# A change to a kernel

A Trainium2 kernel in raw Bass. Each change is traced through the code before it is run; then its result is given, and at the end why.

## The inputs

From the reference program:

~~~python
D_MODEL = 1024
BATCH = 1
SEQ = 256
DEPTH = 2
HEAD_DIM = 64
ROPE_THETA = 10000.0
Q_BLOCK = 128
LN_EPS = 1e-5
ALPHA = (2 * DEPTH) ** 0.25
BETA = (8 * DEPTH) ** -0.25
DIL_PATTERNS = ((128, 1), (512, 4), (2048, 16))
A_GROUPS = len(DIL_PATTERNS)
A_HEADS_PER_GROUP = 4
A_HEADS = A_GROUPS * A_HEADS_PER_GROUP
A_QKV = 3 * A_HEADS * HEAD_DIM
A_OUT = A_HEADS_PER_GROUP * HEAD_DIM
B_Q_HEADS = 8
B_KV_HEADS = 2
B_GROUP = B_Q_HEADS // B_KV_HEADS
B_Q = B_Q_HEADS * HEAD_DIM
B_KV = 3 * 2 * B_KV_HEADS * HEAD_DIM
B_GATE = 3 * B_Q_HEADS
CMP_STRIDE = 16
CMP_LEN = 2 * CMP_STRIDE
CMP_HIDDEN = 256
SLC_BLOCK = 64
SLC_TOPK = 8
WIN = 512
D_IN = A_QKV + B_Q + B_KV + B_GATE + 2 * D_MODEL
MEM_LEN = 256
X_HEADS = 4
X_DIM = X_HEADS * HEAD_DIM
D_FF = 2816
CONV_W = 3
kernel_name = 'hybrid_dilated_nsa_deepnorm_decoder'
_drawn_inputs = setup_inputs
def setup_inputs(seed: int = 0) -> dict:
    key = jax.random.key(seed)
    ks = jax.random.split(key, 23)
    D = D_MODEL
    L = DEPTH
    return {
        'x': _normal(ks[0], (BATCH, SEQ, D), 1.0),
        'mem': _normal(ks[1], (BATCH, MEM_LEN, D), 1.0),
        'w_in': _normal(ks[2], (L, D, D_IN), D ** -0.5),
        'cmp_pos': _normal(ks[3], (L, 2, CMP_LEN, HEAD_DIM), 0.02),
        'cmp_w1': _normal(ks[4], (L, 2, CMP_LEN * HEAD_DIM, CMP_HIDDEN), (CMP_LEN * HEAD_DIM) ** -0.5),
        'cmp_b1': _normal(ks[5], (L, 2, CMP_HIDDEN), 0.01),
        'cmp_w2': _normal(ks[6], (L, 2, CMP_HIDDEN, HEAD_DIM), CMP_HIDDEN ** -0.5),
        'w_branch_a': _normal(ks[7], (L, A_OUT, D), A_OUT ** -0.5),
        'w_branch_b': _normal(ks[8], (L, B_Q, D), B_Q ** -0.5),
        'w_mix_out': _normal(ks[9], (L, D, D), BETA * D ** -0.5),
        'ln1_g': 1.0 + _normal(ks[10], (L, D), 0.02),
        'ln1_b': _normal(ks[11], (L, D), 0.02),
        'w_xq': _normal(ks[12], (L, D, X_DIM), D ** -0.5),
        'w_xkv': _normal(ks[13], (L, D, 2 * X_DIM), D ** -0.5),
        'w_xo': _normal(ks[14], (L, X_DIM, D), BETA * X_DIM ** -0.5),
        'ln2_g': 1.0 + _normal(ks[15], (L, D), 0.02),
        'ln2_b': _normal(ks[16], (L, D), 0.02),
        'w_up': _normal(ks[17], (L, D, 2 * D_FF), D ** -0.5),
        'conv_w': _normal(ks[18], (L, CONV_W, 2 * D_FF), CONV_W ** -0.5),
        'conv_b': _normal(ks[19], (L, 2 * D_FF), 0.01),
        'w_down': _normal(ks[20], (L, D_FF, D), BETA * D_FF ** -0.5),
        'ln3_g': 1.0 + _normal(ks[21], (L, D), 0.02),
        'ln3_b': _normal(ks[22], (L, D), 0.02),
    }
def setup_inputs(seed=0):
    import zlib
    import numpy as np
    out = dict(_drawn_inputs(seed))
    spreads = {}
    factors = {'cmp_pos': 34.401, 'cmp_b1': 64.0, 'conv_b': 8.0}
    for name, (base, spread) in spreads.items():
        noise = np.random.default_rng([zlib.crc32(name.encode()), seed]).standard_normal(out[name].shape)
        drawn = base * np.exp(spread * noise) if base else spread * noise
        out[name] = jnp.asarray(drawn.astype(out[name].dtype))
    for name, factor in factors.items():
        out[name] = (out[name] * factor).astype(out[name].dtype)
    return out
~~~

## The kernel

This version passes the check below. Parts that the changes do not touch are left out, as marked.

~~~python
from contextlib import ExitStack
import numpy as np
import concourse.bass as bass
from concourse import mybir
F32 = mybir.dt.float32
F32R = mybir.dt.float32r
BF16 = mybir.dt.bfloat16
I32 = mybir.dt.int32
ACT = mybir.ActivationFunctionType
ALU = mybir.AluOpType
AX = mybir.AxisListType
P = 128
D = 1024
S = 256
TT = S // P
DEPTH = 2
HD = 64
KT = D // P
# ... lines 19 to 23 left out
FF = 2816
X_HEADS = 4
ALPHA = (2 * DEPTH) ** 0.25
LN_EPS = 1e-5
SCALE = HD ** -0.5
# ... lines 29 to 35 left out
RAW, SPLIT = 3, 4
Z_PLACES = (4, 5, 0, 1, "cmp", 2, 3, 6)
FF_IT = FF // 256
# ... lines 39 to 57 left out
UNITS = plan_units()
NU = len(UNITS)
UNIT_AT = {name: i for i, name in enumerate(UNITS)}
ITEMS = [("A", h, tt) for h in range(A_HPG) for tt in range(TT)]
# ... lines 62 to 64 left out
NI = len(ITEMS)
FIRST_GATE = 4
assert FIRST_GATE + 16 <= NI
Z_GROUPS = {1: ["cmp", "bq"], 2: [0], 3: [1], 4: ["hid"], 5: [2, "cmp2"], 6: ["kct"], 7: ["sw"]}
TWO = ("cmp", "bq", "hid", "sw", 0, 1, 2)
Z_T = sum(2 if kind in TWO else 1 for v in Z_GROUPS.values() for kind in v)
def groups_until(kind):
    n = 0
    for place in sorted(Z_GROUPS):
        for other in Z_GROUPS[place]:
            n += 2 if other in TWO else 1
            if other == kind:
                return n
# ... lines 78 to 85 stand in the diff
def shape_constants():
    half = HD // 2
# ... lines 88 to 94 left out
    for tt in range(TT):
# ... lines 96 to 104 left out
    for tt, at_a, at_b in ((0, B_A0, B_B0), (1, B_A1, B_B1)):
# ... lines 106 to 115 left out
def hybrid_decoder_kernel(nc, w, const_f, const_b, out):
    with ExitStack() as ctx:
        def sb(name, shape, dt=F32):
            return ctx.enter_context(nc.sbuf_tensor(name, shape, dt))
        def sem(name):
            return ctx.enter_context(nc.semaphore(name))
# ... lines 122 to 125 left out
        hT_hi = sb("hT_hi", [P, KT, S], F32R)
        hT_lo = sb("hT_lo", [P, KT, S], F32R)
        memT_hi = sb("memT_hi", [P, KT, S], F32R)
        memT_lo = sb("memT_lo", [P, KT, S], F32R)
# ... lines 130 to 139 left out
        xstat = sb("xstat", [P, 4, 8])
        lnst = sb("lnst", [P, TT, 2, 6])
        lnmv = sb("lnmv", [P, TT, 2])
        lnv = sb("lnv", [P, TT, 8])
# ... lines 144 to 148 left out
            return at
        arena_0 = arena("arena_0", 8192)
# ... lines 151 to 156 stand in the diff
        rope_a = arena_1("rope_a", [P, TT, 512], 8192)
        rope_b = arena_1("rope_b", [P, TT, 512], 12288)
        xv = arena_1("xv", [P, 2, S], 0)
        probT = arena_1("probT", [P, 2, 768], 3072)
# ... lines 161 to 164 left out
        arena_2 = arena("arena_2", 16384)
# ... lines 166 to 173 left out
        xqT = arena_2("xqT", [P, 2, S], 0)
        xprob = arena_2("xprob", [P, 2, 512], 2048)
# ... lines 176 to 181 stand in the diff
        qkT = arena_3("qkT", [P, 12, S], 0)
# ... lines 183 to 192 left out
        xkT = sb("xkT", [P, 2, S])
        ps = ctx.enter_context(nc.psum_tensor("ps", [P, 8, 512], F32))
        flat = ps[:, :, :].rearrange("p b n -> p (b n)")
        ident = cf[:, F_ID:F_ID + P]
# ... lines 197 to 203 stand in the diff
        unit_used = sem("unit_used")
        gb_loaded = sem("gb_loaded")
        prm_loaded = sem("prm_loaded")
        prm_turned = sem("prm_turned")
        ptab_ready = sem("ptab_ready")
        z_evac = sem("z_evac")
        zt_turned = sem("zt_turned")
        zt_evac = sem("zt_evac")
        roped = sem("roped")
# ... lines 213 to 223 left out
        pv_done = sem("pv_done")
# ... lines 225 to 231 left out
        hT_turned = sem("hT_turned")
        hT_hi_ready = sem("hT_hi_ready")
# ... lines 234 to 239 stand in the diff
        x_exp = sem("x_exp")
        x_turned = sem("x_turned")
        x_probT = sem("x_probT")
        x_pv = sem("x_pv")
        x_evac = sem("x_evac")
        xoT_done = sem("xoT_done")
        xoT_hi_ready = sem("xoT_hi_ready")
        xoT_lo_ready = sem("xoT_lo_ready")
# ... lines 248 to 301 left out
        TURNED, OUT = 6 * 512, 7 * 512 + 256
# ... lines 303 to 322 stand in the diff
        def _(pool):
            pool.memset(hid[:, :, :, :, :], 0.0).then_inc(hid_zeroed, 1)
            for layer in range(DEPTH):
                if layer:
                    pool.wait_ge(x_evac, layer * PER["x"])
# ... lines 328 to 337 left out
                for k, (g, b) in enumerate((("ln1_g", "ln1_b"), ("ln2_g", "ln2_b"), ("ln3_g", "ln3_b"))):
# ... lines 339 to 345 stand in the diff
        def _(act):
            done = [0]
            def split_through(n):
                while done[0] <= n and done[0] < DEPTH * NU:
                    k = done[0]
                    act.wait_ge(raw_loaded[k % RAW], 16 * (k // RAW + 1))
                    if k >= SPLIT:
                        act.wait_ge(unit_used, k - SPLIT + 1)
                    size = KT * N_BG if UNITS[k % NU] == ("bg",) else UNIT
                    act.copy(w_hi[:, k % SPLIT, 0:size], raw[:, k % RAW, 0:size]).then_inc(hi_split, 1)
                    done[0] += 1
            def ahead(layer, name):
                split_through(layer * NU + UNIT_AT[name] + SPLIT - 1)
            def used(layer, name):
                act.wait_ge(unit_used, layer * NU + UNIT_AT[name] + 1)
            def hT_high(group, bank, dst, tile0, tt, scale=1.0):
                act.wait_ge(hT_turned, group + 1)
# ... lines 363 to 379 stand in the diff
                act.wait_ge(prm_turned, layer + 1)
                act.copy(ptab[:, :], ps[:, 4, 0:T_END]).then_inc(ptab_ready, 1)
                group = [0]
                def turn_evac(place):
                    for kind in Z_GROUPS.get(place, ()):
                        for tt in range(TT if kind in TWO else 1):
                            act.wait_ge(zt_turned, zt + group[0] + 1)
# ... lines 387 to 418 left out
                for place, c in enumerate(Z_PLACES):
# ... lines 420 to 445 left out
                    else:
                        for tt in range(TT):
                            src = pair[:, tt, :].rearrange("p (b v n) -> p b v n", b=2, v=2)
                            act.copy(st[:, tt, 0:256].rearrange("p (b n) -> p b n", b=2), src[:, :, 0, :])
# ... lines 450 to 455 stand in the diff
                ahead(layer, ("bg",))
                used(layer, ("bg",))
                act.activation(bgt[:, :, :], ps[:, 0:2, 0:N_BG], ACT.Tanh, scale=0.5).then_inc(z_evac, 1)
# ... lines 459 to 478 left out
                for i in range(NI):
# ... lines 480 to 487 left out
                    elif i < FIRST_GATE + 16:
# ... lines 489 to 491 left out
                        if q % 4 == 3:
                            used(layer, ("gate", q // 4, 1))
                            act.activation(gates[:, q // 4, :, :], ps[:, 0:2, :], ACT.Tanh, scale=0.5).then_inc(z_evac, 1)
                ahead(layer, ("wa",))
                for g in range(3):
                    act.wait_ge(yT_done, layer * PER["yt"] + g + 1)
                    act.copy(yT_hi[:, 2 * g:2 * g + 2, :], ps[:, 4 + g, :].rearrange("p (t n) -> p t n", t=2)).then_inc(yT_hi_ready, 1)
                ahead(layer, ("wb", 0))
                ahead(layer, ("wb", 1))
# ... lines 501 to 514 stand in the diff
                        act.wait_ge(x_turned, n - 1)
                    for p in (0, 1):
                        last = act.activation(xprob[:, x % 2, p * S:(p + 1) * S], ps[:, 2 * (x % 2) + p, 0:S], ACT.Exp,
# ... lines 518 to 527 stand in the diff
                        ahead(layer, (name, it))
                        used(layer, (name, it))
# ... lines 530 to 544 left out
                    if it >= 2:
                        used(layer, ("down", it - 2))
# ... lines 547 to 553 stand in the diff
            steps = [0]
            rope_count = [0]
            def step(ins):
                steps[0] += 1
                ins.then_inc(dve_step, 1)
            def settle():
                dve.wait_ge(dve_step, steps[0])
            def split_through(n):
                while done[0] <= n and done[0] < DEPTH * NU:
                    k = done[0]
                    dve.wait_ge(hi_split, k + 1)
                    size = KT * N_BG if UNITS[k % NU] == ("bg",) else UNIT
                    dve.tensor_tensor(w_lo[:, k % SPLIT, 0:size], raw[:, k % RAW, 0:size],
                                      w_hi[:, k % SPLIT, 0:size].bitcast(F32), ALU.subtract).then_inc(lo_split, 1)
                    done[0] += 1
            def ahead(layer, name):
                split_through(layer * NU + UNIT_AT[name] + SPLIT - 1)
            def hT_low(group, bank, hi, lo, tile0, tt, scale=None):
                cols = slice(tt * P, (tt + 1) * P)
                high = hi[:, tile0:tile0 + 4, cols].bitcast(F32)
                src = ps[:, bank, :].rearrange("p (t n) -> p t n", n=P)
                dve.wait_ge(hT_hi_ready, group + 1)
                if scale is None:
                    last = dve.tensor_tensor(lo[:, tile0:tile0 + 4, cols], src, high, ALU.subtract)
                else:
# ... lines 579 to 629 stand in the diff
                zt = layer * PER["zt"]
                def rope(place, n_heads):
                    dve.wait_ge(z_evac, base + place + 1)
                    if rope_count[0]:
                        dve.wait_ge(roped, rope_count[0])
# ... lines 635 to 656 left out
                for place, c in enumerate(Z_PLACES):
# ... lines 658 to 662 left out
                    if place == 2:
                        dve.wait_ge(ptab_ready, layer + 1)
                        dve.wait_ge(zt_evac, zt + groups_until("cmp"))
                        for kv in (0, 1):
                            for g in range(BKV_HEADS):
                                src = xT2[:, 2 * kv + g, :].rearrange("p (n j a) -> p j n a", a=2, j=8)
                                for up in (0, 1):
                                    pos = ptab[:, T_POS + 16 * kv + 8 * up:T_POS + 16 * kv + 8 * (up + 1)]
                                    last = dve.tensor_tensor(
                                        blkf[:, kv, 8 * up:8 * (up + 1), NBLK * g:NBLK * (g + 1)],
                                        src[:, :, up:up + NBLK, 0],
                                        pos.unsqueeze(2).to_broadcast([P, 8, NBLK]), ALU.add)
# ... lines 675 to 680 stand in the diff
                                          blkf[:, :, :, :].rearrange("p v j n -> p (v j n)"),
                                          blk_hi[:, :, :, :].rearrange("p v j n -> p (v j n)").bitcast(F32),
                                          ALU.subtract).then_inc(blk_lo_ready, 1)
                    if place == 6:
                        dve.wait_ge(zt_evac, zt + groups_until("cmp2"))
# ... lines 686 to 799 left out
                for n in (0, 1):
                    dve.wait_ge(unit_used, layer * NU + UNIT_AT[("wb", n)] + 1)
# ... lines 802 to 805 left out
                    dve.tensor_tensor(gates[:, n, :, :], gates[:, n, :, :], gates[:, 2 + n, :, :], ALU.add).then_inc(merged, 1)
# ... lines 807 to 849 stand in the diff
                    for ag, name in enumerate(("ua", "ug")):
# ... lines 851 to 867 left out
                    dve.tensor_tensor(hidf[:, :, :], gelu_a[:, :, :], conv_y[:, it % 2, 1, :, :], ALU.mult).then_inc(hidf_ready, 1)
# ... lines 869 to 871 left out
                    dve.wait_ge(hidf_ready, fn + 1)
# ... lines 873 to 879 stand in the diff
                pe.matmul(dst, s_hi, m_hi, start=start, stop=False, skip_group_check=True)
                pe.matmul(dst, s_hi, m_lo, start=False, stop=False, skip_group_check=True)
                return pe.matmul(dst, s_lo, m_hi, start=False, stop=stop, skip_group_check=True)
            def take(layer, name):
                n = layer * NU + UNIT_AT[name]
                pe.wait_ge(lo_split, n + 1)
                return unit_view(w_hi, n % SPLIT, name), unit_view(w_lo, n % SPLIT, name)
            def turn(group_sem, bank, sources):
                for b, src in enumerate(sources):
                    last = pe.transpose(ps[:, bank, b * P:(b + 1) * P], src, ident)
# ... lines 890 to 920 stand in the diff
                for b in (0, 1):
# ... lines 922 to 944 left out
                def z_turn(place):
                    for kind in Z_GROUPS.get(place, ()):
                        for tt in range(TT if kind in TWO else 1):
# ... lines 948 to 965 left out
                            else:
# ... lines 967 to 975 stand in the diff
                            for half in (0, 1):
                                whi, wlo = take(layer, ("cmp", kv, half))
# ... lines 978 to 1132 left out
                for tt in range(TT):
                    cols = slice(tt * P, (tt + 1) * P)
                    for n in (0, 1):
                        for half in (0, 1):
                            whi, wlo = take(layer, ("mix", n, half))
                            for kk in range(4):
                                k = 4 * half + kk
                                last = product(ps[:, 2 * tt + n, :], hT_hi[:, k, cols], hT_lo[:, k, cols],
# ... lines 1141 to 1199 stand in the diff
                    whi, wlo = take(layer, ("down", it))
                    for tt in range(TT):
                        cols = slice(tt * P, (tt + 1) * P)
# ... lines 1203 to 1211 left out
                for it in range(FF_IT):
                    for ag, name in enumerate(("ua", "ug")):
# ... lines 1214 to 1221 left out
                        last.then_inc(unit_used, 1)
                    if it:
                        down(it - 1)
# ... lines 1225 to 1231 stand in the diff
def kernel(**inputs):
# ... lines 1233 to 1243 left out
~~~

## The check

Each version is built for the chip and then run in the instruction-level simulator with its race detector on. The run must end, and the outputs must be finite and agree with the reference within bounds. A version can fail by a data race, a semaphore race, a deadlock, NaN or inf, wrong values, a read of memory that it has not written, or a refusal by the build. The simulator fills memory that was never written with NaN and refuses most reads of bytes that still belong to an earlier tile.

## Change 1, to the kernel above

~~~diff
--- before.py
+++ after.py
@@ -78,8 +78,10 @@
 STAGING_FREE = {2: groups_until("bq"), 3: groups_until("bq"), 5: groups_until(1), 7: groups_until(2)}
 ROPES_BEFORE = {"bq": 2, 0: 3, 1: 4, 2: 5, "sw": 6}
 BG_EVAC = len(Z_PLACES) + 1
-PER = dict(unit=NU, z_evac=BG_EVAC + 4, zt=Z_T, roped=6, item=NI, yt=3, ht=16, ln=6, conv=2 * FF_IT, ffn=FF_IT, x=4)
+PER = dict(unit=NU, z_evac=BG_EVAC + 4, zt=Z_T, roped=6, item=NI, yt=3, ht=16, ln=12, conv=2 * FF_IT, ffn=FF_IT, x=4)
 HT0 = 8
+def start_group(layer):
+    return HT0 + layer * PER["ht"] - 4 if layer else 0
 F_ID, F_COS, F_SIN, F_BD, F_KC, F_KS, F_END = 0, 128, 256, 384, 392, 456, 520
 B_ID, B_A0, B_A1, B_B0, B_B1, B_C, B_END = 0, 128, 512, 1280, 1408, 1664, 1696
 T_CONV, T_CB, T_POS, T_B1, T_END = 0, 132, 176, 208, 212
@@ -151,6 +153,7 @@
         gb = arena_0("gb", [P, 2, D], 0)
         prob = arena_0("prob", [P, 2, 768], 0)
         hidn = arena_0("hidn", [2 * NBLK, 2, CMP_HID], 6144)
+        mem_n = arena_0("mem_n", [P, TT, D], 0)
         arena_1 = arena("arena_1", 16384)
         staging = arena_1("staging", [P, 2, TT, 512], 0)
         const_staged = arena_1("const_staged", [P, B_END], 0)
@@ -176,6 +179,7 @@
         xo_n = arena_2("xo_n", [P, TT, S], 6144)
         xoT_hi = arena_2("xoT_hi", [P, 2, S], 8192, F32R)
         xoT_lo = arena_2("xoT_lo", [P, 2, S], 10240, F32R)
+        xq_n = arena_2("xq_n", [P, TT, S], 12288)
         hid_hi = arena_2("hid_hi", [P, 2, 2, S], 0, F32R)
         hid_lo = arena_2("hid_lo", [P, 2, 2, S], 4096, F32R)
         arena_3 = arena("arena_3", 12288 + 4096)
@@ -197,7 +201,8 @@
         identb = cb[:, B_ID:B_ID + P]
         const_loaded = sem("const_loaded")
         cb_ready = sem("cb_ready")
-        act_in_loaded = sem("act_in_loaded")
+        x_loaded = [sem(f"x_loaded{i}") for i in range(TT)]
+        mem_loaded = sem("mem_loaded")
         raw_loaded = [sem(f"raw_loaded{i}") for i in range(RAW)]
         hi_split = sem("hi_split")
         lo_split = sem("lo_split")
@@ -234,6 +239,9 @@
         hT_lo_ready = sem("hT_lo_ready")
         res_done = sem("res_done")
         ln_done = sem("ln_done")
+        xq_done = sem("xq_done")
+        xqn_ready = sem("xqn_ready")
+        xqT_done = sem("xqT_done")
         xq_ready = sem("xq_ready")
         x_scores = sem("x_scores")
         x_shift = sem("x_shift")
@@ -303,20 +311,24 @@
         block = ctx.enter_context(nc.Block())
         @block.sync
         def _(sp):
+            def load_x(tt):
+                sp.dma_start(h[:, tt, :], w["x"][0, tt * P:(tt + 1) * P, :]).then_inc(x_loaded[tt], 16)
+            load_x(0)
             sp.dma_start(cf[:, :], const_f).then_inc(const_loaded, 16)
-            sp.dma_start(h[:, :, :], w["mem"][0].rearrange("(t p) d -> p t d", p=P)).then_inc(act_in_loaded, 16)
-            sp.dma_start(const_staged[:, :], const_b).then_inc(const_loaded, 16)
             for layer in range(DEPTH):
                 for u, name in enumerate(UNITS):
                     n = layer * NU + u
                     if n >= RAW:
                         sp.wait_ge(lo_split, n - RAW + 1)
+                    if n == 1:
+                        load_x(1)
                     if n == 3:
-                        sp.wait_ge(hT_turned, 4)
-                        sp.dma_start(h[:, :, :], w["x"][0].rearrange("(t p) d -> p t d", p=P)).then_inc(act_in_loaded, 16)
+                        sp.dma_start(const_staged[:, :], const_b).then_inc(const_loaded, 16)
+                    if n == 4:
+                        sp.dma_start(mem_n[:, :, :], w["mem"][0].rearrange("(t p) d -> p t d", p=P)).then_inc(mem_loaded, 16)
                     sp.dma_start(unit_view(raw, n % RAW, name), unit_source(layer, name)).then_inc(raw_loaded[n % RAW], 16)
             for tt in range(TT):
-                sp.wait_ge(ln_done, DEPTH * PER["ln"] - TT + tt + 1)
+                sp.wait_ge(ln_done, DEPTH * PER["ln"] - 2 * TT + 2 * tt + 2)
                 sp.dma_start(out[0, tt * P:(tt + 1) * P, :], h[:, tt, :]).then_inc(out_stored, 16)
             sp.wait_ge(out_stored, 16 * TT)
         @block.gpsimd
@@ -339,7 +351,7 @@
                     if k == 0:
                         pool.wait_ge(probT_done, NI * (layer + 1))
                     else:
-                        pool.wait_ge(ln_done, layer * PER["ln"] + 2 * k)
+                        pool.wait_ge(ln_done, layer * PER["ln"] + 4 * k)
                     pool.dma_start(gb[:, 0, :], w[g][layer:layer + 1, :].partition_broadcast(P)).then_inc(gb_loaded, 16)
                     pool.dma_start(gb[:, 1, :], w[b][layer:layer + 1, :].partition_broadcast(P)).then_inc(gb_loaded, 16)
         @block.scalar
@@ -363,17 +375,16 @@
                 act.activation(dst[:, tile0:tile0 + 4, tt * P:(tt + 1) * P],
                                ps[:, bank, :].rearrange("p (t n) -> p t n", n=P),
                                ACT.Identity, scale=scale).then_inc(hT_hi_ready, 1)
-            def layer_norm_high(layer, k):
-                for tt in range(TT):
-                    for half in (0, 1):
-                        hT_high(HT0 + layer * PER["ht"] + 4 * (k + 1) + 2 * tt + half, 4 + 2 * tt + half, hT_hi, 4 * half, tt)
+            def layer_norm_high(layer, k, tt):
+                for half in (0, 1):
+                    hT_high(HT0 + layer * PER["ht"] + 4 * (k + 1) + 2 * tt + half, 4 + 2 * tt + half, hT_hi, 4 * half, tt)
+            split_through(0)
             for g in range(4):
-                hT_high(g, g, memT_hi, 4 * (g % 2), g // 2)
+                if g == 2:
+                    split_through(2)
+                hT_high(g, 4 + g, hT_hi, 4 * (g % 2), g // 2)
             act.wait_ge(const_loaded, 32)
             act.copy(cb[:, :], const_staged[:, :]).then_inc(cb_ready, 1)
-            split_through(2)
-            for g in range(4):
-                hT_high(4 + g, 4 + g, hT_hi, 4 * (g % 2), g // 2)
             for layer in range(DEPTH):
                 base = layer * PER["z_evac"]
                 zt = layer * PER["zt"]
@@ -450,6 +461,9 @@
                             last = act.copy(bv[:, tt, :, :], src[:, :, 1, :])
                     last.then_inc(z_evac, 1)
                     turn_evac(place - 1)
+                    if place == 1 and layer == 0:
+                        for g in range(4):
+                            hT_high(4 + g, 4 + (g + 1) % 4, memT_hi, 4 * (g % 2), g // 2)
                     if place == 2:
                         act.wait_ge(blkf_ready, 2 * (layer + 1))
                         act.copy(blk_hi[:, :, :, :], blkf[:, :, :, :]).then_inc(blk_hi_ready, 1)
@@ -501,14 +515,21 @@
                 for n in (0, 1):
                     for tt in range(TT):
                         hT_high(HT0 + layer * PER["ht"] + 2 * n + tt, 2 * n + tt, hT_hi, 4 * n, tt, scale=0.5)
-                for n in (0, 1):
-                    for half in (0, 1):
-                        ahead(layer, ("mix", n, half))
-                layer_norm_high(layer, 0)
-                ahead(layer, ("xq",))
-                used(layer, ("xq",))
-                act.copy(xqT[:, :, :], ps[:, 0, :].rearrange("p (t n) -> p t n", t=2)).then_inc(xq_ready, 1)
-                for x in range(4):
+                for n, half in ((0, 0), (0, 1), (1, 0)):
+                    ahead(layer, ("mix", n, half))
+                layer_norm_high(layer, 0, 0)
+                ahead(layer, ("mix", 1, 1))
+                def queries(tt):
+                    n = layer * TT + tt
+                    if tt == 0:
+                        act.wait_ge(xq_done, layer + 1)
+                    else:
+                        used(layer, ("xq",))
+                    act.copy(xq_n[:, tt, :], ps[:, 4 + 2 * tt, 0:S]).then_inc(xqn_ready, 1)
+                    act.wait_ge(xqT_done, n + 1)
+                    act.copy(xqT[:, :, tt * P:(tt + 1) * P],
+                             ps[:, 5 + 2 * tt, 0:S].rearrange("p (t n) -> p t n", t=2)).then_inc(xq_ready, 1)
+                def x_exponentials(x):
                     n = layer * PER["x"] + x
                     act.wait_ge(x_shift, n + 1)
                     if x >= 2:
@@ -518,10 +539,21 @@
                                               scale=SCALE, bias=xstat[:, 1, 2 * x + p:2 * x + p + 1],
                                               accum_out=xstat[:, 2, 2 * x + p:2 * x + p + 1])
                     last.then_inc(x_exp, 1)
-                act.wait_ge(xoT_done, layer + 1)
-                act.copy(xoT_hi[:, :, :], ps[:, 1, :].rearrange("p (t n) -> p t n", t=2)).then_inc(xoT_hi_ready, 1)
+                queries(0)
+                ahead(layer, ("xq",))
+                x_exponentials(0)
+                layer_norm_high(layer, 0, 1)
+                x_exponentials(1)
+                queries(1)
+                x_exponentials(2)
+                x_exponentials(3)
+                for tt in range(TT):
+                    act.wait_ge(xoT_done, layer * TT + tt + 1)
+                    act.copy(xoT_hi[:, :, tt * P:(tt + 1) * P],
+                             ps[:, 4 * tt, 0:S].rearrange("p (t n) -> p t n", t=2)).then_inc(xoT_hi_ready, 1)
                 ahead(layer, ("xo",))
-                layer_norm_high(layer, 1)
+                for tt in range(TT):
+                    layer_norm_high(layer, 1, tt)
                 for it in range(FF_IT):
                     cn, fn = layer * PER["conv"] + 2 * it, layer * PER["ffn"] + it
                     for ag, name in enumerate(("ua", "ug")):
@@ -547,7 +579,9 @@
                     act.copy(hid_hi[:, it % 2, :, :], hidf[:, :, :]).then_inc(hid_hi_ready, 1)
                 ahead(layer, ("down", FF_IT - 1))
                 if layer < DEPTH - 1:
-                    layer_norm_high(layer, 2)
+                    layer_norm_high(layer, 2, 0)
+                    split_through(NU * (layer + 1) + SPLIT - 1)
+                    layer_norm_high(layer, 2, 1)
         @block.vector
         def _(dve):
             done = [0]
@@ -579,51 +613,53 @@
                     last = dve.scalar_tensor_tensor(out=lo[:, tile0:tile0 + 4, cols], in0=src, scalar=scale, in1=high,
                                                     op0=ALU.mult, op1=ALU.subtract)
                 last.then_inc(hT_lo_ready, 1)
-            def layer_norm(layer, k, last_unit):
-                for tt in range(TT):
-                    if tt == 0:
-                        dve.wait_ge(res_done, 3 * layer + k + 1)
-                    else:
-                        dve.wait_ge(unit_used, layer * NU + UNIT_AT[last_unit] + 1)
-                    ht = h[:, tt, :]
-                    step(dve.scalar_tensor_tensor(out=ht, in0=ht, scalar=ALPHA, in1=flat[:, 1024 * tt:1024 * (tt + 1)],
-                                                  op0=ALU.mult, op1=ALU.add))
+            def layer_norm(layer, k, tt, last_unit, between=None):
+                if tt == 0:
+                    dve.wait_ge(res_done, 3 * layer + k + 1)
+                else:
+                    dve.wait_ge(unit_used, layer * NU + UNIT_AT[last_unit] + 1)
+                for c in (0, 1):
+                    cols = slice(512 * c, 512 * (c + 1))
+                    step(dve.scalar_tensor_tensor(out=h[:, tt, cols], in0=h[:, tt, cols], scalar=ALPHA,
+                                                  in1=ps[:, 2 * tt + c, :], op0=ALU.mult, op1=ALU.add))
+                settle()
+                for c in (0, 1):
+                    step(dve.bn_stats(lnst[:, tt, c, :], h[:, tt, 512 * c:512 * (c + 1)]))
+                settle()
+                step(dve.bn_aggr(lnmv[:, tt, :], lnst[:, tt, :, :].rearrange("p a b -> p (a b)")))
+                if between:
+                    between()
+                settle()
+                dve.wait_ge(gb_loaded, 32 * (3 * layer + k + 1))
+                for c in (0, 1):
+                    cols = slice(512 * c, 512 * (c + 1))
+                    step(dve.scalar_tensor_tensor(out=h[:, tt, cols], in0=h[:, tt, cols], scalar=lnmv[:, tt, 0:1],
+                                                  in1=gb[:, 0, cols], op0=ALU.subtract, op1=ALU.mult))
+                v, r, a, b = (lnv[:, tt, i:i + 1] for i in range(4))
+                step(dve.tensor_scalar(v, lnmv[:, tt, 1:2], LN_EPS, None, ALU.add))
+                step(dve.tensor_scalar(b, lnmv[:, tt, 1:2], LN_EPS, -0.5, ALU.add, ALU.mult))
+                settle()
+                step(dve.tensor_scalar(a.bitcast(I32), v.bitcast(I32), 1, None, ALU.logical_shift_right))
+                settle()
+                step(dve.tensor_scalar(r.bitcast(I32), a.bitcast(I32), -1.0, float(0x5F3759DF), ALU.mult, ALU.add))
+                settle()
+                for _ in range(3):
+                    step(dve.scalar_tensor_tensor(out=a, in0=r, scalar=b, in1=r, op0=ALU.mult, op1=ALU.mult))
                     settle()
-                    for c in (0, 1):
-                        step(dve.bn_stats(lnst[:, tt, c, :], h[:, tt, 512 * c:512 * (c + 1)]))
+                    step(dve.scalar_tensor_tensor(out=r, in0=a, scalar=1.5, in1=r, op0=ALU.add, op1=ALU.mult))
                     settle()
-                    step(dve.bn_aggr(lnmv[:, tt, :], lnst[:, tt, :, :].rearrange("p a b -> p (a b)")))
-                    settle()
-                    v, r, a, b = (lnv[:, tt, i:i + 1] for i in range(4))
-                    step(dve.tensor_scalar(v, lnmv[:, tt, 1:2], LN_EPS, None, ALU.add))
-                    settle()
-                    step(dve.tensor_scalar(a.bitcast(I32), v.bitcast(I32), 1, None, ALU.logical_shift_right))
-                    settle()
-                    step(dve.tensor_scalar(r.bitcast(I32), a.bitcast(I32), -1.0, float(0x5F3759DF), ALU.mult, ALU.add))
-                    settle()
-                    for _ in range(3):
-                        step(dve.scalar_tensor_tensor(out=a, in0=r, scalar=v, in1=r, op0=ALU.mult, op1=ALU.mult))
-                        settle()
-                        step(dve.tensor_scalar(b, a, -0.5, 1.5, ALU.mult, ALU.add))
-                        settle()
-                        step(dve.tensor_tensor(r, r, b, ALU.mult))
-                        settle()
-                    step(dve.tensor_scalar(ht, ht, lnmv[:, tt, 0:1], r, ALU.subtract, ALU.mult))
-                    settle()
-                    dve.wait_ge(gb_loaded, 32 * (3 * layer + k + 1))
-                    step(dve.tensor_tensor(ht, ht, gb[:, 0, :], ALU.mult))
-                    settle()
-                    dve.tensor_tensor(ht, ht, gb[:, 1, :], ALU.add).then_inc(ln_done, 1)
-                if k == 2 and layer == DEPTH - 1:
-                    return
-                for tt in range(TT):
-                    for half in (0, 1):
-                        hT_low(HT0 + layer * PER["ht"] + 4 * (k + 1) + 2 * tt + half, 4 + 2 * tt + half, hT_hi, hT_lo, 4 * half, tt)
+                for c in (0, 1):
+                    cols = slice(512 * c, 512 * (c + 1))
+                    dve.scalar_tensor_tensor(out=h[:, tt, cols], in0=h[:, tt, cols], scalar=r,
+                                             in1=gb[:, 1, cols], op0=ALU.mult, op1=ALU.add).then_inc(ln_done, 1)
+            def layer_norm_low(layer, k, tt):
+                for half in (0, 1):
+                    hT_low(HT0 + layer * PER["ht"] + 4 * (k + 1) + 2 * tt + half, 4 + 2 * tt + half, hT_hi, hT_lo, 4 * half, tt)
+            split_through(0)
             for g in range(4):
-                hT_low(g, g, memT_hi, memT_lo, 4 * (g % 2), g // 2)
-            split_through(2)
-            for g in range(4):
-                hT_low(4 + g, 4 + g, hT_hi, hT_lo, 4 * (g % 2), g // 2)
+                if g == 2:
+                    split_through(2)
+                hT_low(g, 4 + g, hT_hi, hT_lo, 4 * (g % 2), g // 2)
             dve.wait_ge(const_loaded, 32)
             for layer in range(DEPTH):
                 base = layer * PER["z_evac"]
@@ -675,6 +711,9 @@
                             last.then_inc(blkf_ready, 1)
                     if c != 3:
                         rope(place, 8 if c < 3 else 4)
+                    if place == 1 and layer == 0:
+                        for g in range(4):
+                            hT_low(4 + g, 4 + (g + 1) % 4, memT_hi, memT_lo, 4 * (g % 2), g // 2)
                     if place == 2:
                         dve.wait_ge(blk_hi_ready, layer + 1)
                         dve.tensor_tensor(blk_lo[:, :, :, :].rearrange("p v j n -> p (v j n)"),
@@ -807,43 +846,62 @@
                 for n in (0, 1):
                     for tt in range(TT):
                         hT_low(HT0 + layer * PER["ht"] + 2 * n + tt, 2 * n + tt, hT_hi, hT_lo, 4 * n, tt, scale=0.5)
-                for n in (0, 1):
-                    for half in (0, 1):
-                        if (n, half) == (0, 0):
-                            ahead(layer, ("mix", n, half))
-                layer_norm(layer, 0, ("mix", 1, 1))
+                ahead(layer, ("mix", 0, 0))
+                layer_norm(layer, 0, 0, None)
+                ahead(layer, ("mix", 0, 1))
+                layer_norm_low(layer, 0, 0)
+                ahead(layer, ("mix", 1, 0))
+                layer_norm(layer, 0, 1, ("mix", 1, 1))
+                def x_maximum(x):
+                    mx, shift = xstat[:, 0, 2 * x:2 * x + 2], xstat[:, 1, 2 * x:2 * x + 2]
+                    dve.wait_ge(x_scores, layer * PER["x"] + x + 1)
+                    step(dve.reduce_max(mx, ps[:, 2 * (x % 2):2 * (x % 2) + 2, 0:S], AX.X))
+                    settle()
+                    dve.tensor_scalar(shift, mx, -SCALE, None, ALU.mult).then_inc(x_shift, 1)
+                def x_probabilities(x):
+                    n = layer * PER["x"] + x
+                    dve.wait_ge(x_exp, n + 1)
+                    step(dve.reciprocal(xstat[:, 3, 2 * x:2 * x + 2], xstat[:, 2, 2 * x:2 * x + 2]))
+                    dve.wait_ge(x_turned, n + 1)
+                    if x >= 2:
+                        dve.wait_ge(x_pv, n - 1)
+                    else:
+                        dve.wait_ge(pv_done, NI * (layer + 1))
+                    dve.tensor_copy(probT[:, x % 2, 0:512], ps[:, 4 + x % 2, :]).then_inc(x_probT, 1)
+                def x_outputs(x):
+                    tt, j = x // 2, x % 2
+                    settle()
+                    dve.wait_ge(x_pv, layer * PER["x"] + x + 1)
+                    dve.tensor_tensor(xo_n[:, tt, P * j:P * (j + 1)].rearrange("p (g d) -> p g d", d=HD),
+                                      ps[:, 6 + x % 2, 0:P].rearrange("p (g d) -> p g d", d=HD),
+                                      xstat[:, 3, 2 * x:2 * x + 2].unsqueeze(2).to_broadcast([P, 2, HD]),
+                                      ALU.mult).then_inc(x_evac, 1)
+                def xo_low(tt):
+                    dve.wait_ge(xoT_hi_ready, layer * TT + tt + 1)
+                    cols = slice(tt * P, (tt + 1) * P)
+                    dve.tensor_tensor(xoT_lo[:, :, cols], ps[:, 4 * tt, 0:S].rearrange("p (t n) -> p t n", t=2),
+                                      xoT_hi[:, :, cols].bitcast(F32), ALU.subtract).then_inc(xoT_lo_ready, 1)
+                x_maximum(0)
+                layer_norm_low(layer, 0, 1)
+                x_maximum(1)
+                x_probabilities(0)
                 ahead(layer, ("mix", 1, 1))
+                x_maximum(2)
+                x_probabilities(1)
+                x_outputs(0)
+                x_maximum(3)
                 ahead(layer, ("xq",))
-                for x in range(5):
-                    n = layer * PER["x"] + x
-                    if x < 4:
-                        tt, j = x // 2, x % 2
-                        mx, shift = xstat[:, 0, 2 * x:2 * x + 2], xstat[:, 1, 2 * x:2 * x + 2]
-                        dve.wait_ge(x_scores, n + 1)
-                        step(dve.reduce_max(mx, ps[:, 2 * (x % 2):2 * (x % 2) + 2, 0:S], AX.X))
-                        settle()
-                        dve.tensor_scalar(shift, mx, -SCALE, None, ALU.mult).then_inc(x_shift, 1)
-                        dve.wait_ge(x_exp, n + 1)
-                        step(dve.reciprocal(xstat[:, 3, 2 * x:2 * x + 2], xstat[:, 2, 2 * x:2 * x + 2]))
-                        dve.wait_ge(x_turned, n + 1)
-                        if x >= 2:
-                            dve.wait_ge(x_pv, n - 1)
-                        else:
-                            dve.wait_ge(pv_done, NI * (layer + 1))
-                        dve.tensor_copy(probT[:, x % 2, 0:512], ps[:, 4 + x % 2, :]).then_inc(x_probT, 1)
-                    if x:
-                        px = x - 1
-                        ptt, pj = px // 2, px % 2
-                        settle()
-                        dve.wait_ge(x_pv, n)
-                        dve.tensor_tensor(xo_n[:, ptt, P * pj:P * (pj + 1)].rearrange("p (g d) -> p g d", d=HD),
-                                          ps[:, 6 + px % 2, 0:P].rearrange("p (g d) -> p g d", d=HD),
-                                          xstat[:, 3, 2 * px:2 * px + 2].unsqueeze(2).to_broadcast([P, 2, HD]),
-                                          ALU.mult).then_inc(x_evac, 1)
-                dve.wait_ge(xoT_hi_ready, layer + 1)
-                dve.tensor_tensor(xoT_lo[:, :, :], ps[:, 1, :].rearrange("p (t n) -> p t n", t=2),
-                                  xoT_hi[:, :, :].bitcast(F32), ALU.subtract).then_inc(xoT_lo_ready, 1)
-                layer_norm(layer, 1, ("xo",))
+                x_probabilities(2)
+                x_outputs(1)
+                x_probabilities(3)
+                x_outputs(2)
+                xo_low(0)
+                x_outputs(3)
+                xo_low(1)
+                layer_norm(layer, 1, 0, None)
+                layer_norm(layer, 1, 1, ("xo",))
+                for tt in range(TT):
+                    layer_norm_low(layer, 1, tt)
                 ahead(layer, ("xo",))
                 for it in range(FF_IT):
                     cn, fn = layer * PER["conv"] + 2 * it, layer * PER["ffn"] + it
@@ -873,7 +931,12 @@
                     dve.tensor_tensor(hid_lo[:, it % 2, :, :], hidf[:, :, :], hid_hi[:, it % 2, :, :].bitcast(F32),
                                       ALU.subtract).then_inc(hid_lo_ready, 1)
                 ahead(layer, ("down", FF_IT - 1))
-                layer_norm(layer, 2, ("down", FF_IT - 1))
+                more = layer < DEPTH - 1
+                layer_norm(layer, 2, 0, None)
+                layer_norm(layer, 2, 1, ("down", FF_IT - 1), (lambda: layer_norm_low(layer, 2, 0)) if more else None)
+                if more:
+                    split_through(NU * (layer + 1) + SPLIT - 1)
+                    layer_norm_low(layer, 2, 1)
         @block.tensor
         def _(pe):
             def product(dst, s_hi, s_lo, m_hi, m_lo, start, stop):
@@ -890,31 +953,33 @@
                 last.then_inc(group_sem, 1)
             def turn_h(tt, half, bank):
                 turn(hT_turned, bank, [h[:, tt, 512 * half + P * b:512 * half + P * (b + 1)] for b in range(4)])
-            def layer_norm_turn(layer, k):
-                for tt in range(TT):
-                    pe.wait_ge(ln_done, layer * PER["ln"] + 2 * k + tt + 1)
-                    for half in (0, 1):
-                        turn_h(tt, half, 4 + 2 * tt + half)
-            def columns(layer, name, halves, bank0, width, k_of, k_stop):
+            def layer_norm_turn(layer, k, tt):
+                for half in (0, 1):
+                    pe.wait_ge(ln_done, layer * PER["ln"] + 4 * k + 2 * tt + half + 1)
+                    turn_h(tt, half, 4 + 2 * tt + half)
+            def columns(layer, name, halves, bank0, width, k_of, k_stop, tiles=range(TT)):
                 whi, wlo = take(layer, name)
                 for kk in halves:
                     k = k_of + kk
-                    for tt in range(TT):
+                    for tt in tiles:
                         cols = slice(tt * P, (tt + 1) * P)
                         last = product(ps[:, bank0 + tt, 0:width], hT_hi[:, k, cols], hT_lo[:, k, cols],
                                        whi[:, kk, :], wlo[:, kk, :], k == 0, k == k_stop)
                 return last
-            pe.wait_ge(const_loaded, 32)
-            for n in (0, 1):
-                pe.wait_ge(act_in_loaded, 16 * (n + 1))
-                for tt in range(TT):
+            def input_turn(layer, tt):
+                if layer:
+                    layer_norm_turn(layer - 1, 2, tt)
+                else:
+                    pe.wait_ge(x_loaded[tt], 16)
                     for half in (0, 1):
-                        turn_h(tt, half, 4 * n + 2 * tt + half)
+                        turn_h(tt, half, 4 + 2 * tt + half)
+            pe.wait_ge(const_loaded, 16)
             for layer in range(DEPTH):
                 base = layer * PER["z_evac"]
                 zt = layer * PER["zt"]
                 ht = HT0 + layer * PER["ht"]
-                pe.wait_ge(hT_lo_ready, ht)
+                input_turn(layer, 0)
+                pe.wait_ge(hT_lo_ready, start_group(layer) + 2)
                 pe.wait_ge(prm_loaded, 80 * (layer + 1))
                 for b in range(4):
                     pe.transpose(ps[:, 4, 44 * b:44 * (b + 1)], prm_c[:, b, :], ident[0:44, 0:44])
@@ -967,9 +1032,29 @@
                                 src = [staging[:, place % 2, tt, P * b:P * (b + 1)] for b in range(4)]
                             turn(zt_turned, 4 + group[0] % 4, src)
                             group[0] += 1
+                for tt in range(TT):
+                    for place, c in enumerate(Z_PLACES[:2]):
+                        for half in (0, 1):
+                            last = columns(layer, ("z", c, half), range(4), 2 * place, 512, 4 * half, 7, (tt,))
+                            if tt:
+                                last.then_inc(unit_used, 1)
+                        if tt == 0 and place == 0:
+                            input_turn(layer, 1)
+                    if tt == 0:
+                        pe.wait_ge(hT_lo_ready, start_group(layer) + 4)
+                if layer == 0:
+                    pe.wait_ge(mem_loaded, 16)
+                    for g in range(4):
+                        if g == 3:
+                            pe.wait_ge(ptab_ready, 1)
+                        turn(hT_turned, 4 + (g + 1) % 4,
+                             [mem_n[:, g // 2, 512 * (g % 2) + P * b:512 * (g % 2) + P * (b + 1)] for b in range(4)])
                 for place, c in enumerate(Z_PLACES):
-                    if place >= 2:
-                        pe.wait_ge(z_evac, base + place - 1)
+                    if place < 2:
+                        continue
+                    pe.wait_ge(z_evac, base + place - 1)
+                    if place == 2 and layer == 0:
+                        pe.wait_ge(hT_lo_ready, HT0)
                     if c == "cmp":
                         pe.wait_ge(blk_lo_ready, layer + 1)
                         for kv in (0, 1):
@@ -1141,59 +1226,85 @@
                                                whi[:, kk, :], wlo[:, kk, :], k == 0, k == 7)
                             if tt == 1:
                                 last.then_inc(unit_used, 1)
+                        if tt == 1 and n == 0:
+                            layer_norm_turn(layer, 0, 0)
                     if tt == 0:
                         last.then_inc(res_done, 1)
-                layer_norm_turn(layer, 0)
-                pe.wait_ge(hT_lo_ready, ht + 8)
-                whi, wlo = take(layer, ("xq",))
-                for j in (0, 1):
+                xn = layer * PER["x"]
+                def queries(tt):
+                    pe.wait_ge(hT_lo_ready, ht + 6 + 2 * tt)
+                    whi, wlo = take(layer, ("xq",))
+                    cols = slice(tt * P, (tt + 1) * P)
                     for k in range(KT):
-                        last = product(ps[:, 0, S * j:S * (j + 1)], whi[:, k, P * j:P * (j + 1)], wlo[:, k, P * j:P * (j + 1)],
-                                       hT_hi[:, k, :], hT_lo[:, k, :], k == 0, k == KT - 1)
-                last.then_inc(unit_used, 1)
-                pe.wait_ge(xq_ready, layer + 1)
-                for x in range(6):
-                    n = layer * PER["x"] + x
-                    if x < 4:
-                        tt, j = x // 2, x % 2
-                        if x >= 2:
-                            pe.wait_ge(x_exp, n - 1)
-                        for p in (0, 1):
-                            part = slice(HD * p, HD * (p + 1))
-                            last = pe.matmul(ps[:, 2 * (x % 2) + p, 0:S], xqT[part, j, tt * P:(tt + 1) * P],
-                                             xkT[part, j, :], start=True, stop=True, skip_group_check=True)
-                        last.then_inc(x_scores, 1)
-                    if 1 <= x < 5:
-                        px = x - 1
-                        pe.wait_ge(x_exp, n)
-                        if px >= 2:
-                            pe.wait_ge(x_probT, n - 2)
-                        turn(x_turned, 4 + px % 2, [xprob[:, px % 2, P * b:P * (b + 1)] for b in range(4)])
+                        last = product(ps[:, 4 + 2 * tt, 0:S], hT_hi[:, k, cols], hT_lo[:, k, cols],
+                                       whi[:, k, :], wlo[:, k, :], k == 0, k == KT - 1)
+                    last.then_inc(xq_done if tt == 0 else unit_used, 1)
+                def queries_turn(tt):
+                    pe.wait_ge(xqn_ready, layer * TT + tt + 1)
+                    turn(xqT_done, 5 + 2 * tt, [xq_n[:, tt, P * j:P * (j + 1)] for j in (0, 1)])
+                def x_score(x):
+                    tt, j = x // 2, x % 2
+                    pe.wait_ge(xq_ready, layer * TT + tt + 1)
                     if x >= 2:
-                        px = x - 2
-                        j = px % 2
-                        pe.wait_ge(x_probT, n - 1)
-                        if px >= 2:
-                            pe.wait_ge(x_evac, n - 3)
-                        for p in (0, 1):
-                            for kt in (0, 1):
-                                b = 2 * p + kt
-                                last = pe.matmul(ps[:, 6 + px % 2, HD * p:HD * (p + 1)], probT[:, px % 2, P * b:P * (b + 1)],
-                                                 xv[:, kt, HD * (2 * j + p):HD * (2 * j + p + 1)], start=(kt == 0),
-                                                 stop=(kt == 1), skip_group_check=True)
-                        last.then_inc(x_pv, 1)
-                pe.wait_ge(x_evac, 4 * (layer + 1))
-                turn(xoT_done, 1, [xo_n[:, tt, P * t:P * (t + 1)] for t in (0, 1) for tt in range(TT)])
-                pe.wait_ge(xoT_lo_ready, layer + 1)
-                whi, wlo = take(layer, ("xo",))
-                for tt in range(TT):
+                        pe.wait_ge(x_exp, xn + x - 1)
+                    for p in (0, 1):
+                        part = slice(HD * p, HD * (p + 1))
+                        last = pe.matmul(ps[:, 2 * (x % 2) + p, 0:S], xqT[part, j, tt * P:(tt + 1) * P],
+                                         xkT[part, j, :], start=True, stop=True, skip_group_check=True)
+                    last.then_inc(x_scores, 1)
+                def x_turn(x):
+                    pe.wait_ge(x_exp, xn + x + 1)
+                    if x >= 2:
+                        pe.wait_ge(x_probT, xn + x - 1)
+                    turn(x_turned, 4 + x % 2, [xprob[:, x % 2, P * b:P * (b + 1)] for b in range(4)])
+                def x_values(x):
+                    j = x % 2
+                    pe.wait_ge(x_probT, xn + x + 1)
+                    if x >= 2:
+                        pe.wait_ge(x_evac, xn + x - 1)
+                    for p in (0, 1):
+                        for kt in (0, 1):
+                            b = 2 * p + kt
+                            last = pe.matmul(ps[:, 6 + x % 2, HD * p:HD * (p + 1)], probT[:, x % 2, P * b:P * (b + 1)],
+                                             xv[:, kt, HD * (2 * j + p):HD * (2 * j + p + 1)], start=(kt == 0),
+                                             stop=(kt == 1), skip_group_check=True)
+                    last.then_inc(x_pv, 1)
+                def outputs_turn(tt):
+                    pe.wait_ge(x_evac, xn + 2 * tt + 2)
+                    turn(xoT_done, 4 * tt, [xo_n[:, tt, P * t:P * (t + 1)] for t in (0, 1)])
+                def output_product(tt):
+                    pe.wait_ge(xoT_lo_ready, layer * TT + tt + 1)
+                    whi, wlo = take(layer, ("xo",))
                     cols = slice(tt * P, (tt + 1) * P)
                     for n in (0, 1):
                         for k in (0, 1):
                             last = product(ps[:, 2 * tt + n, :], xoT_hi[:, k, cols], xoT_lo[:, k, cols],
                                            whi[:, k, 512 * n:512 * (n + 1)], wlo[:, k, 512 * n:512 * (n + 1)], k == 0, k == 1)
                     last.then_inc(res_done if tt == 0 else unit_used, 1)
-                layer_norm_turn(layer, 1)
+                queries(0)
+                queries_turn(0)
+                x_score(0)
+                layer_norm_turn(layer, 0, 1)
+                x_score(1)
+                queries(1)
+                x_turn(0)
+                queries_turn(1)
+                x_score(2)
+                x_turn(1)
+                x_values(0)
+                pe.wait_ge(xq_ready, (layer + 1) * TT)
+                x_score(3)
+                x_values(1)
+                x_turn(2)
+                x_turn(3)
+                x_values(2)
+                outputs_turn(0)
+                x_values(3)
+                output_product(0)
+                outputs_turn(1)
+                output_product(1)
+                for tt in range(TT):
+                    layer_norm_turn(layer, 1, tt)
                 pe.wait_ge(hT_lo_ready, ht + 12)
                 def down(it):
                     pe.wait_ge(hid_lo_ready, layer * PER["ffn"] + it + 1)
@@ -1225,7 +1336,6 @@
                 down(FF_IT - 1)
                 if layer < DEPTH - 1:
                     pe.wait_ge(conv_done, PER["conv"] * (layer + 1))
-                    layer_norm_turn(layer, 2)
 _INS = ["x", "mem", "w_in", "cmp_pos", "cmp_w1", "cmp_b1", "cmp_w2", "w_branch_a", "w_branch_b", "w_mix_out",
         "ln1_g", "ln1_b", "w_xq", "w_xkv", "w_xo", "ln2_g", "ln2_b", "w_up", "conv_w", "conv_b", "w_down",
         "ln3_g", "ln3_b"]
~~~

### Trace

1. The hunks, in order.
- Constants: `ln` goes from 6 to 12, and `start_group` is new.
- New buffers: `mem_n` in `arena_0` (bytes 0–8191) and `xq_n` in `arena_2` (12288–14335).
- Semaphores: `x_loaded[2]`, `mem_loaded`, `xq_done`, `xqn_ready` and `xqT_done` are new; `act_in_loaded` goes.
- SP: x is loaded in halves, `const_b` moves to `n == 3`, and `mem_n` loads at `n == 4`.
- Pool: the `gb` wait becomes `4 * k`.
- ACT: the start order, memory evacuation at place 1, and the cross-attention order.
- DVE: layer norm in halves with other algebra, and the cross-attention order.
- PE: `input_turn`, the first two z places by token tile, `const_loaded` 16 in place of 32, and cross-attention split by tile.

2. Layer norm counts. There are 2 layers × 3 norms × 2 tiles × 2 halves = 24 increments of `ln_done`, which is `DEPTH*12`. The output waits are 22 for tile 0 and 24 for tile 1. Pool waits 4 for k=1 and 8 for k=2. PE waits `4*k + 2*tt + half + 1`: 1, 2, 3, 4 in the first norm. All agree with the order in which DVE issues them.

3. Layer norm algebra. `b = -0.5(var+eps)`, `a = r*b*r`, `r = (a+1.5)*r` is one Newton step for the inverse root. `(h-mean)*g`, then `*r + beta`, gives the right result. `settle()` stands between each dependent pair, which the Trainium skill's vector engine page requires on one engine. Closed.

4. The start, banks. Tile 0 turns into banks 4, 5, and PE waits `hT_lo_ready` 2 before the parameter transposes reuse bank 4. Tile 1 goes to 6, 7. Memory groups use 5, 6, 7, 4, and `g == 3` waits `ptab_ready` before bank 4. Evacuation uses the same `4 + (g + 1) % 4`. PE waits `HT0` = 8 before place 2 turns more. Closed.

5. Does the start deadlock? The first tile needs units 0 and 1 for place 0. ACT and DVE split unit 0, evacuate groups 0 and 1, then split to unit 2. PE's `input_turn(layer, 1)` follows place 0 of tile 0, so groups 2 and 3 arrive. Unit 3 does not need a used slot, since 3 < SPLIT. Unit 4 waits `unit_used` 1, raised in tile 1. The printed lines show no cycle; the `ahead` calls inside the place loop are left out.

6. Layer 1 start. `start_group(1)` = 8+16−4 = 20, and the groups of norm 2 are 20–23. PE waits 22, then 24. `ahead` of the last `down` has split to unit NU+2, enough for place 0 of tile 0. Bank 2 is written only after `input_turn(1, 1)` waits `ln_done` for tile 1, which follows the DVE read of banks 2 and 3. The `between` callback waits high parts whose turn depends on tile 0 only. No cycle.

7. Mix. Call its first unit m. ACT's third `ahead` splits to m+5, needing `unit_used` m+2, raised by tile 1's n=0, before PE's `layer_norm_turn(layer, 0, 0)`. The raw slot for m+5 needs the low part of m+2, already made. DVE reaches m+4 (`xq`) before its tile 0 low parts. Order closes.

8. Cross-attention banks. Query tile 0 goes to bank 4, its turn to 5; tile 1 to 6 and 7. Scores 0/2 use banks 0–1 and 1/3 use 2–3. `x_turn(0)` reuses bank 4 after `xqn_ready`; `x_turn(1)` reuses 5 after `xq_ready`; `x_values(0)` reuses 6 after `xqn_ready` 2; `x_values(1)` reuses 7 after `xq_ready`. `outputs_turn(0)` takes bank 0 after `x_turn(2)` waited `x_exp` 3, and `outputs_turn(1)` takes bank 4 after the copy of `x_turn(2)`, implied by `x_evac` 4. Each holds.

9. Cross-attention progress. DVE's `x_probabilities(0)` needs `x_turn(0)`, which PE issues after `queries(1)`; that needs DVE's `layer_norm_low(layer, 0, 1)`, issued earlier. `x_probabilities(2)` needs `x_turn(2)`, after `x_values(1)`, which needs `x_probT` 2, already raised. `x_outputs(2)` needs `x_values(2)`, before `outputs_turn(0)`. No wait reaches back.

10. `const_loaded`. Writers: `sp.dma_start(cf[:, :], const_f).then_inc(const_loaded, 16)` at the start, and `const_staged` with `.then_inc(const_loaded, 16)` at `n == 3`. Waits: PE `pe.wait_ge(const_loaded, 16)`, ACT and DVE 32. Question: can the second load's increments help meet PE's 16 before `cf` has landed?

11. What precedes the second load? At n=3 SP runs `wait_ge(lo_split, 1)`. That is DVE's `split_through(0)`, the first thing printed in its start section, waiting `hi_split` 1; ACT's `split_through(0)` waits `raw_loaded[0]` 16. None of these waits on `const_loaded`, and no turn from PE is needed for unit 0. So `const_b` may be issued while `cf` is in flight. The same queue does not help: the Trainium skill's DMA page says completion is not FIFO per issuing engine, and that two DMAs in flight sharing one semaphore can pass a wait before the earlier has landed. At n=4, `lo_split` 2 comes behind group evacuations that need PE's turns, hence behind the wait; at n=3 that order is missing.

12. Consequence: PE's wait for 16 can be met by a mix of increments from `cf` and `const_b`, and `ident` in `cf` could then be read while it is still written. In the earlier form every waiter asked for 32, the whole sum, so no mix mattered.

13. Remaining memory. `mem_n` shares `arena_0` with `gb`, `prob` and `hidn`, whose printed uses come after PE's memory turns. `xq_n` ends at 14336 of 16384; neighbours in left-out lines cannot be checked. `const_staged` lies under `staging`, but ACT copies it out before its place loop.

14. Forecast: arithmetic, banks and progress trace cleanly. The one unclosed place is `const_loaded` with a partial wait of 16 and two unordered DMA increments. A race detector that checks orders rather than timings should report it as a semaphore race at PE's first wait, before anything else goes wrong.

Verdict before the run: it fails with a semaphore race (chance of passing: 27 in 100).

### Result

The version passed the check.

## Why change 1 passed

A near version deadlocked:

~~~text
DeadlockException: Deadlock detected!
simulate(): machine quiescent with 50 timeline(s) still parked — deadlock:
  core 0 I-100: parked on SemWait { wait: SyncWait { sync_type: semaphore, id: 109, ant_name: Some("lo_split"), wait_mode: sem_ge_imm, wait_value: Some(2), wait_reg: None }, receive_overhead_ns: 0 }
  core 0 I-1595: parked on SemWait { wait: SyncWait { sync_type: semaphore, id: 139, ant_name: Some("hT_hi_ready"), wait_mode: sem_ge_imm, wait_value: Some(3), wait_reg: None }, receive_overhead_ns: 7 }
[cut]
~~~

From that version to this one:

~~~diff
--- before.py
+++ after.py
@@ -381,6 +381,7 @@
             split_through(0)
             for g in range(4):
+                if g == 2:
+                    split_through(2)
                 hT_high(g, 4 + g, hT_hi, 4 * (g % 2), g // 2)
-            split_through(2)
             act.wait_ge(const_loaded, 32)
             act.copy(cb[:, :], const_staged[:, :]).then_inc(cb_ready, 1)
@@ -657,6 +658,7 @@
             split_through(0)
             for g in range(4):
+                if g == 2:
+                    split_through(2)
                 hT_low(g, 4 + g, hT_hi, hT_lo, 4 * (g % 2), g // 2)
-            split_through(2)
             dve.wait_ge(const_loaded, 32)
             for layer in range(DEPTH):
~~~

The easiest place to break is the start. PE's `input_turn(layer, 1)` comes after place 0 of tile 0, whose two halves `take` units 0 and 1, so PE needs `lo_split` 2 before it turns groups 2 and 3. ACT and DVE split only unit 0 first. What keeps this live is `if g == 2: split_through(2)` on both engines: unit 1 is split after groups 0 and 1, and before either engine waits for group 2.

The near version ran `split_through(2)` after all four groups. ACT would then wait for `hT_turned` 3, which only PE's second tile raises, while PE waits for unit 1. The message fits. One instruction is parked on `lo_split` 2, the value that PE needs for unit 1 and SP needs at `n == 4`; which of them I-100 is, it does not say. I-1595, parked on `hT_hi_ready` 3, is likely DVE's `hT_low` for g = 2. The rule is from the code: an engine's waits stand in its program order, so a split placed after a wait cannot feed what that wait depends on.

The trace in hindsight. Step 11 went wrong. It found the chain `wait_ge(lo_split, 1)`, `hi_split` 1, `raw_loaded[0]` 16, then dropped it because completion is "not FIFO per issuing engine". Unit 0's load is issued on SP after `cf`. The Trainium skill's DMA page says each semaphore increment lands only after every earlier write from that SDMA engine, and its counterexample is a later k = 1 DMA behind a k = 16 one. On that statement, if unit 0's load uses all the engines that `cf` uses (likely with 128 partitions; the source shapes are not printed), its full 16 puts `cf`'s increments before the issue of `const_b`, and increments ordered after those that PE's wait counted are safe. Ring order alone does not give this, since a write after an earlier write is not ordered there. Step 11 never asked which engines unit 0's load covers. Steps 12 and 14 inherit the error. The checker reported no semaphore race; a chip run is not run.

Step 5 had read the deciding order correctly: groups 0 and 1, then "split to unit 2".

To carry over. When a turn is moved behind a product, check on every engine that the splits feeding that product precede the waits on that turn. Before calling a partial wait on a semaphore shared by two DMAs a race, check whether the second's increments are ordered after the wait or after the increments that the wait counted.
